# A change to a kernel

A Trainium2 kernel in raw Bass. Each change is traced through the code before it is run; then its result is given, and at the end why.

## The inputs

From the reference program:

~~~python
D_MODEL = 1024
BATCH = 1
SEQ = 256
DEPTH = 4
N_MIXERS = 3
N_MLA_LAYERS = (DEPTH + 2) // 3
N_SWA_LAYERS = (DEPTH + 1) // 3
N_FOX_LAYERS = DEPTH // 3
BLOCK = 128
NEG_INF = -1e30
RMS_EPS = 1e-6
LN_EPS = 1e-5
DEEPNORM_ALPHA = (2 * DEPTH) ** 0.25
DEEPNORM_BETA = (8 * DEPTH) ** -0.25
MLA_HEADS = 16
MLA_NOPE_DIM = 64
MLA_ROPE_DIM = 32
MLA_V_DIM = 64
MLA_Q_RANK = 384
MLA_KV_RANK = 256
ROPE_THETA = 10000.0
MLA_WIDTH = MLA_HEADS * MLA_V_DIM
MLA_IN = MLA_Q_RANK + MLA_KV_RANK + MLA_ROPE_DIM + MLA_WIDTH
SWA_Q_HEADS = 16
SWA_KV_HEADS = 4
SWA_GROUP = SWA_Q_HEADS // SWA_KV_HEADS
SWA_HEAD_DIM = 64
WINDOW = 128
SWA_WIDTH = SWA_Q_HEADS * SWA_HEAD_DIM
SWA_KV_WIDTH = SWA_KV_HEADS * SWA_HEAD_DIM
SWA_IN = 2 * SWA_WIDTH + 2 * SWA_KV_WIDTH
FOX_HEADS = 16
FOX_HEAD_DIM = 64
FOX_WIDTH = FOX_HEADS * FOX_HEAD_DIM
FOX_IN = 4 * FOX_WIDTH + FOX_HEADS
DEPTH_2 = 1
POOL_WINDOWS = (2, 4, 8, 16)
POOL_GROUPS = len(POOL_WINDOWS)
POOL_WIDTH = D_MODEL // 2
EPS = 1e-6
def setup_inputs(seed=0):
    out = dict(first_inputs(seed))
    for name, value in second_inputs(seed + 1).items():
        if name != "x":
            out[name + "_2"] = value
    return out
def setup_inputs(seed=0):
    import zlib
    import numpy as np
    out = dict(_drawn_inputs(seed))
    spreads = {}
    factors = {'mla_q_norm': 8.0,
     'mla_kv_norm': 8.0,
     'swa_sinks': 8.0,
     'b_ada_2': 4.449,
     'norm_mix_g_2': 8.0,
     'pool_scale_2': 3.227,
     'norm_ffn_g_2': 23.878,
     'norm_final_g_2': 7.813}
    for name, (base, spread) in spreads.items():
        noise = np.random.default_rng([zlib.crc32(name.encode()), seed]).standard_normal(out[name].shape)
        drawn = base * np.exp(spread * noise) if base else spread * noise
        out[name] = jnp.asarray(drawn.astype(out[name].dtype))
    for name, factor in factors.items():
        out[name] = (out[name] * factor).astype(out[name].dtype)
    return out
~~~

## The kernel

This version passes the check below. Parts that the changes do not touch are left out, as marked.

~~~python
import concourse.bass as bass
import numpy as np
from concourse import mybir
from contextlib import ExitStack
F32 = mybir.dt.float32
F32R = mybir.dt.float32r
U32 = mybir.dt.uint32
ALU = mybir.AluOpType
ACT = mybir.ActivationFunctionType
AX = mybir.AxisListType
P = 128
S = 256
B = S // P
D = 1024
KD = D // P
DEPTH = 4
ALPHA = float((2 * DEPTH) ** 0.25)
LN_EPS = 1e-5
RMS_EPS = 1e-6
NEG = -1e30
HEADS = 16
HD = 64
Q_RANK, KV_RANK, ROPE = 384, 256, 32
MLA_DK = HD + ROPE
MLA_IN = Q_RANK + KV_RANK + ROPE + D
LATENT = Q_RANK + KV_RANK
MLA_GATE = LATENT + ROPE
SWA_KV = 4
SWA_GROUP = HEADS // SWA_KV
WINDOW = 128
MOBA_HEADS = 8
AW = MOBA_HEADS * HD
ROT = HD // 4
POOL_WINDOWS = (2, 4, 8, 16)
PG = len(POOL_WINDOWS)
PEER_HEADS = 8
GT = 4
NKEYS = 128
TOPK = 16
HK = PEER_HEADS * TOPK
COLS = 512
CK = 4
CHUNK = CK * COLS
PIECE = CHUNK // 2
PACE = 15
PK = CK // 2
RAW = 2
RING = 4
PAIRS = 2
ARENA = NKEYS * S
X_TOK = 22528
REST = X_TOK + B * D
KEPT = [("ident", P), ("iota", NKEYS), ("zeros", P)]
TABLES = KEPT + [("causal", 384), ("band", 384), ("dist", 384), ("tri", P), ("ones", P),
                 ("mcos", 32), ("msin", 32), ("bcos", 16), ("bsin", 16), ("headrow", HEADS)]
KEPT_W = sum(n for _, n in KEPT)
TABLE_W = sum(n for _, n in TABLES)
def rope_table(theta, dim, fn):
    inv = (np.float32(theta) ** (-np.arange(0, dim, 2, dtype=np.float32) / np.float32(dim))).astype(np.float32)
    ang = np.arange(S, dtype=np.float32)[:, None] * inv[None, :]
    return fn(ang).astype(np.float32).reshape(B, P, dim // 2).transpose(1, 0, 2).reshape(P, -1)
def tables():
    i = np.arange(P)[:, None]
    j = np.arange(P)[None, :]
    own = np.where(j <= i, 0.0, NEG)
    prev = np.where(j > i, 0.0, NEG)
# ... lines 67 to 71 left out
    parts = {
        "ident": np.eye(P), "causal": np.concatenate([own, zero, own], 1),
        "band": np.concatenate([own, prev, own], 1), "dist": np.concatenate([i - j, i - j + WINDOW, i - j], 1),
        "iota": np.broadcast_to(j, (P, P)), "tri": (i <= j) * 1.0, "ones": np.ones((P, P)),
        "mcos": rope_table(10000.0, ROPE, np.cos), "msin": rope_table(10000.0, ROPE, np.sin),
        "bcos": rope_table(500000.0, ROT, np.cos), "bsin": rope_table(500000.0, ROT, np.sin),
# ... lines 78 to 80 left out
def forget_rows():
    rows = np.zeros((P, 2, S), np.float32)
    for r in (0, HD):
        rows[r:r + HEADS, 0] = 1.0
        rows[r + 32:r + 32 + HEADS, 1] = 1.0
    return rows.reshape(P, 2 * S)
def pool_bands():
    out = np.zeros((PG, S, S), np.float32)
    for g, w in enumerate(POOL_WINDOWS):
        for t in range(S):
            lo = max(t + 1 - w, 0)
            out[g, lo:t + 1, t] = np.float32(1.0) / np.float32(min(t + 1, w))
            out[g, t, t] -= 1.0
    return np.ascontiguousarray(out.reshape(PG, B, P, S).transpose(2, 1, 0, 3)).reshape(P, B * PG * S)
class Unit:
    def __init__(self, plan, kind, dst, how, ktiles=KD, cols=COLS, pieces=0, k0=0, col0=0, tiles=4, width=P, pair=None):
        self.kind, self.dst, self.how = kind, dst, how
        self.ktiles, self.cols, self.pieces, self.k0, self.col0 = ktiles, cols, pieces, k0, col0
        self.tiles, self.width = tiles, width
        self.n = len(plan)
        self.pair = self.n % PAIRS if pair is None else pair
        last = plan[-1].count if plan else {"act": 0, "dve": 0}
        self.count = dict(last)
# ... lines 104 to 116 left out
def build(nc, x_in, stream, table_in, bands_in, ln_in, mla_norm_in, sinks_in, wf_in, bf_in, c_in, bada_in, g2_in,
          pool_w_in, pool_scale_in, aug_in, keys_in, x_spill, gate_spill, out):
    n_chunks = stream.shape[0]
    with ExitStack() as ctx:
        def sb(name, shape, dt=F32):
            return ctx.enter_context(nc.sbuf_tensor(name, shape, dt))
        def sem(name):
            return ctx.enter_context(nc.semaphore(name))
# ... lines 125 to 134 left out
        scratch = sb("scratch", [P, 6 * 384])
# ... lines 136 to 151 left out
        banks = ctx.enter_context(nc.psum_tensor("banks", [P, 8, COLS], F32))
        def const(name):
            names = [n for n, _ in TABLES]
            a = sum(n for _, n in TABLES[:names.index(name)])
            n = dict(TABLES)[name]
            if a < KEPT_W:
                return kept[:, a:a + n]
            return arena[:, REST + a - KEPT_W:REST + a - KEPT_W + n]
        def cut(at, *dims):
            n = int(np.prod(dims))
            v = arena[:, at:at + n]
            if len(dims) == 1:
                return v
            names = "abc"[:len(dims)]
            spec = {names[k]: dims[k] for k in range(1, len(dims))}
            return v.rearrange(f"p ({' '.join(names)}) -> p {' '.join(names)}", **spec)
        def bank_of(unit, part):
            return banks[:, 2 * unit.pair + part, :]
        ident = const("ident")
        x_tok = cut(X_TOK, B, D)
        ln_gb = cut(28928, 2, D)
# ... lines 173 to 179 left out
        moba = dict(mod=cut(0, 6, D), h=cut(6144, B, D), u=cut(8192, B, AW), q=cut(9216, B, AW), k=cut(10240, B, AW),
# ... lines 181 to 183 left out
                    bands=cut(29184, B, PG, S))
        peer = dict(h=cut(6144, B, D), qT=cut(8192, 2 * PEER_HEADS, S), keys=cut(12288, 2 * PEER_HEADS * NKEYS),
                    scores=cut(28672, B, 2 * PEER_HEADS, NKEYS), pick=cut(22528, B, 3, HK),
                    cand=cut(24576, PEER_HEADS, TOPK * TOPK), eq=cut(26624, PEER_HEADS, TOPK * TOPK))
        top = [scratch[:, 512 * n:512 * (n + 1)] for n in range(3)]
# ... lines 189 to 193 left out
        cpf = cut(24064, 2, HK)
        hidx = scratch[:, 1536:2304].rearrange("p (a t) -> p a t", a=3)
        hot1 = scratch[:, 0:512].rearrange("p (k t n) -> p k t n", k=2, t=GT)
        hot2 = scratch[:, 512:1536].rearrange("p (k t n) -> p k t n", k=2, t=GT)
        backT, x_end, gate2, final_gain, y_end = cut(0, KD, S), cut(2048, B, D), cut(4096, D), cut(5120, D), cut(6144, B, D)
        hidden = arena[:, :].rearrange("p (n t) -> p n t", t=S)
        plan = []
        def turn_units(dstT, tiles, width=P, how=COPY2, t_at=0):
            found = []
            for t0 in range(0, tiles, 4):
                n = min(4, tiles - t0)
                cuts = [(t_at + t0, t_at + t0 + min(n, 2))] + ([(t_at + t0 + 2, t_at + t0 + n)] if n > 2 else [])
                dst = [cut if dstT is None else dstT[0:width, cut[0]:cut[1]] for cut in cuts]
                found.append(Unit(plan, "turn", dst, how[:len(dst)], col0=t0, tiles=n, width=width))
            return found
        def split_turn_units(tiles, t_at=0):
            return turn_units(None, tiles, how=SPLIT2, t_at=t_at)
        def token_units(dst, width, how=COPY2, pieces=4, **k):
            return [Unit(plan, "token", [dst[:, b, c:min(c + COLS, width)] for b in range(B)], how,
                         cols=min(COLS, width - c), pieces=pieces, **k) for c in range(0, width, COLS)]
        def feature_units(dst, tiles, how=COPY2):
            return [Unit(plan, "feature", [dst[:, t:t + 2], dst[:, t + 2:t + 4]], how, pieces=4) for t in range(0, tiles, 4)]
        def residual_units():
            return [Unit(plan, "token", [x_tok[:, b, c:c + COLS] for b in range(B)],
                         [("dve", "residual")] * 2, pieces=4) for c in range(0, D, COLS)]
        layers = []
        for l in range(DEPTH):
            kind = ("mla", "swa", "fox")[l % 3]
            L = dict(kind=kind, l=l)
# ... lines 223 to 236 left out
            else:
# ... lines 238 to 242 left out
                L["cum"] = [Unit(plan, "own", [cum[:, :, :]], [("dve", "copy")])]
                L["cumT"] = [Unit(plan, "own", [None], [("dve", "cumT")])]
                L["oT"] = split_turn_units(KD)
            L["out"] = residual_units()
            layers.append(L)
        M = dict(kind="moba", l=DEPTH)
# ... lines 249 to 253 left out
        M["k"] = token_units(moba["k"], AW)
        M["v"] = token_units(moba["v"], AW)
        M["gates"] = token_units(moba["gates"], 2 * D, SIGM2)
        M["diffT"] = [Unit(plan, "own", [moba["diffT"][:, 0:2], moba["diffT"][:, 2:4]], COPY2)]
        M["mixT"] = [Unit(plan, "own", [(0, 2), (2, 4)], [("both", "pool_scale")] * 2)]
        M["qT"] = turn_units(moba["qT"], 4)
        M["kT"] = turn_units(moba["kT"], 4)
        M["oT"] = split_turn_units(4, t_at=4)
        M["pool"] = [Unit(plan, "token", [moba["m"][:, b, c * COLS:(c + 1) * COLS] for b in range(B)], [("dve", "gate_pool")] * 2,
                          ktiles=4, pieces=2, col0=c) for c in range(2)]
        M["attn"] = [Unit(plan, "token", [moba["m"][:, b, c * COLS:(c + 1) * COLS] for b in range(B)], [("dve", "gate_attn")] * 2,
                          ktiles=4, pieces=2, k0=4, col0=c) for c in range(2)]
        M["mT"] = split_turn_units(KD)
        M["out"] = [Unit(plan, "token", [x_tok[:, b, c:c + COLS] for b in range(B)], [("dve", "gate1")] * 2, col0=c, pieces=4)
                    for c in range(0, D, COLS)]
        E = {}
        E["hT"] = split_turn_units(KD)
        E["q"] = feature_units(peer["qT"], 2 * PEER_HEADS)
        E["scores"] = [Unit(plan, "own", [peer["scores"][:, b, 4 * j:4 * j + 4] for b in range(B)], COPY2) for j in range(4)]
        E["pick"] = [Unit(plan, "turn", [hidx[:, 0:2], hidx[:, 2:3]], COPY2, tiles=3, pair=3)]
        x_loaded, tables_loaded, ln_loaded, norm_loaded = sem("x_loaded"), sem("tables_loaded"), sem("ln_loaded"), sem("norm_loaded")
        spilled, keys_loaded, end_loaded = sem("spilled"), sem("keys_loaded"), sem("end_loaded")
        piece_hi, piece_lo, hidden_hi, hidden_lo = sem("piece_hi"), sem("piece_lo"), sem("hidden_hi"), sem("hidden_lo")
        fox_loaded, moba_loaded, g2_loaded, aug_loaded = sem("fox_loaded"), sem("moba_loaded"), sem("g2_loaded"), sem("aug_loaded")
        chunk_landed = [sem(f"chunk_landed{s}") for s in range(RAW)]
        piece_used, unit_full = sem("piece_used"), sem("unit_full")
        evac_act, evac_dve = sem("evac_act"), sem("evac_dve")
        x_ready = sem("x_ready")
        ln_used = sem("ln_used")
        dve_order, act_order = sem("dve_order"), sem("act_order")
        var_ready, dev_ready = sem("var_ready"), sem("dev_ready")
        squares_ready, latent_ready, gate_silu = sem("squares_ready"), sem("latent_ready"), sem("gate_silu")
        q_roped, k_built = sem("q_roped"), sem("k_built")
        scores_full, scores_taken, max_ready = sem("scores_full"), sem("scores_taken"), sem("max_ready")
        probs_ready, probsT_full, probsT_ready = sem("probs_ready"), sem("probsT_full"), sem("probsT_ready")
        out_full, out_taken = sem("out_full"), sem("out_taken")
        f_abs, f_exp, f_log, aug_ready, aug_used = sem("f_abs"), sem("f_exp"), sem("f_log"), sem("aug_ready"), sem("aug_used")
        c_silu, c_rep, h_ready, merged_ready = sem("c_silu"), sem("c_rep"), sem("h_ready"), sem("merged_ready")
        eps_ready = sem("eps_ready")
        shifted_ready, exp_ready, pick_ready = sem("shifted_ready"), sem("exp_ready"), sem("pick_ready")
        a_taken = sem("a_taken")
        wf_split = sem("wf_split")
        hot_ready, g_full, g_taken = sem("hot_ready"), sem("g_full"), sem("g_taken")
        v_full, back_copied, back_full, rms_ready, stored = sem("v_full"), sem("back_copied"), sem("back_full"), sem("rms_ready"), sem("stored")
        pool_dma = sem("pool_dma")
        evac_sem = {"act": evac_act, "dve": evac_dve}
        def wait_full(eng, unit):
            if unit.pieces:
                eng.wait_ge(piece_used, unit.pieces_done)
            else:
                eng.wait_ge(unit_full, unit.fulls)
        def wait_put(eng, units):
            for e in ("act", "dve"):
                counts = [part[e] for u in units for part in u.part_count if e in part]
                if counts:
                    eng.wait_ge(evac_sem[e], max(counts))
        block = ctx.enter_context(nc.Block())
        n_pieces = 2 * n_chunks
        FIRST_U = n_pieces - 2 * NKEYS
        FIRST_V = n_pieces - NKEYS
        HALF = NKEYS // 2
        @block.sync
        def _(sp):
            sp.dma_start(x_tok, x_in.rearrange("(b p) d -> p b d", p=P)).then_inc(x_loaded, 16)
            sp.dma_start(kept[:, :], table_in[:, 0:KEPT_W]).then_inc(tables_loaded, 16)
            for s in range(RAW):
                sp.dma_start(raw[:, s], stream[s]).then_inc(chunk_landed[s], 16)
            sp.dma_start(arena[:, REST:REST + TABLE_W - KEPT_W], table_in[:, KEPT_W:]).then_inc(tables_loaded, 16)
            with sp.Fori(1, n_chunks // RAW) as turn:
                for s in range(RAW):
                    sp.wait_ge(piece_lo, 2 * RAW * turn - 2 * RAW + 2 * s + 2)
                    sp.dma_start(raw[:, s], stream[RAW * turn + s]).then_inc(chunk_landed[s], 16)
            for b in range(B):
                sp.wait_ge(rms_ready, b + 1)
                sp.dma_start(out[b * P:(b + 1) * P, :], y_end[:, b]).then_inc(stored, 16)
            sp.wait_ge(stored, 16 * B)
        @block.gpsimd
        def _(pool):
            def load(dst, src, signal):
                pool.dma_start(dst, src).then_inc(signal, 16)
            def rows(src):
                return src.partition_broadcast(P)
            load(mla["g"], rows(mla_norm_in[0]), norm_loaded)
            load(ln_gb.rearrange("p a n -> p (a n)"), rows(ln_in[0]), ln_loaded)
            load(sink[:, :], rows(sinks_in), fox_loaded)
# ... lines 339 to 356 left out
            pool.wait_ge(merged_ready, 1)
            load(peer["keys"], keys_in, keys_loaded)
            pool.wait_ge(x_ready, DEPTH + 1)
            pool.dma_start(x_spill, x_tok).then_inc(spilled, 16)
# ... lines 361 to 367 left out
        def _(pe):
            piece = [0]
            def bank_free(unit):
                if unit.n >= PAIRS and unit.pair < PAIRS:
                    wait_put(pe, [plan[unit.n - PAIRS]])
            def take_piece():
                pe.wait_ge(piece_lo, piece[0] + 1)
                s = piece[0] % RING
                return [w[:, s].rearrange("p (k n) -> p k n", n=COLS) for w in (w_hi, w_lo)]
            def drop_piece(mm):
                piece[0] += 1
                mm.then_inc(piece_used, 1)
            def parts_product(out, stationary, moving, first, last, **k):
                pe.matmul(out, stationary[0], moving[0], start=first, stop=False, **k)
                pe.matmul(out, stationary[0], moving[1], start=False, stop=False, **k)
                return pe.matmul(out, stationary[1], moving[0], start=False, stop=last, **k)
# ... lines 384 to 411 left out
            def turn(unit, src):
                bank_free(unit)
                for t in range(unit.tiles):
                    for b in range(B):
                        c = (unit.col0 + t) * unit.width
                        mm = pe.transpose(bank_of(unit, t // 2)[0:unit.width, (t % 2) * S + b * P:(t % 2) * S + (b + 1) * P],
                                          src[:, b, c:c + unit.width], ident)
                mm.then_inc(unit_full, 1)
# ... lines 420 to 438 left out
                def turn_probs(h):
                    g = g0 + h
                    pe.wait_ge(probs_ready, g + 1)
                    if g >= 1:
                        pe.wait_ge(probsT_ready, g)
                    for c in range(3):
                        mm = pe.transpose(banks[:, 6, c * P:(c + 1) * P], probs[:, g % 2, c * P:(c + 1) * P], ident)
                    mm.then_inc(probsT_full, 1)
                def outputs(h):
                    g = g0 + h
                    pe.wait_ge(probsT_ready, g + 1)
                    if g >= 1:
                        pe.wait_ge(out_taken, g)
                    o = banks[:, 7, 0:2 * HD]
                    pt = probsT[:, g % 2]
                    pe.matmul(o[:, 0:HD], pt[:, 0:P], v(h, 0), start=True, stop=True, skip_group_check=True)
                    pe.matmul(o[:, HD:2 * HD], pt[:, P:2 * P], v(h, 0), start=False, stop=False, skip_group_check=True)
                    pe.matmul(o[:, HD:2 * HD], pt[:, 2 * P:3 * P], v(h, 1), start=False, stop=True,
                              skip_group_check=True).then_inc(out_full, 1)
# ... lines 458 to 467 left out
            for L in layers:
# ... lines 469 to 493 left out
                elif L["kind"] == "swa":
                    for u in L["q"] + L["kv"] + L["gate"]:
                        project(u)
                    wait_put(pe, L["q"] + L["kv"])
                    def half(h):
                        return HD * (h // SWA_GROUP % 2)
                    attention(HEADS,
                              lambda h: attn["qT"][half(h):half(h) + HD, h // 8 * 4 + h % 4],
                              lambda h: attn["kT"][half(h):half(h) + HD, h // 8],
                              lambda h, b: attn["v"][:, b, HD * (h // SWA_GROUP):HD * (h // SWA_GROUP + 1)])
                    o = attn["o"]
                else:
# ... lines 506 to 519 left out
                    o2 = bank_of(unit, 0)
                    pe.matmul(o2[:, 0:HEADS], const("tri"), forget[:, 0], start=True, stop=True, skip_group_check=True)
                    pe.matmul(o2[:, HEADS:2 * HEADS], const("ones"), forget[:, 0], start=False, stop=False, skip_group_check=True)
                    pe.matmul(o2[:, HEADS:2 * HEADS], const("tri"), forget[:, 1], start=False, stop=True,
                              skip_group_check=True).then_inc(unit_full, 1)
                    wait_put(pe, [unit])
# ... lines 526 to 614 left out
            def first_table(j, s):
                pe.wait_ge(piece_lo, FIRST_U + j + s + 1)
                pe.wait_ge(a_taken, j + s + 1)
                w = [x[:, s].rearrange("p (k n) -> p k n", n=P) for x in (w_hi, w_lo)]
                for k in range(KD):
                    mm = parts_product(banks[:, s, 0:S], [x[:, k] for x in w], [xT_hi[:, k], xT_lo[:, k]], k == 0, k == KD - 1)
                mm.then_inc(piece_used, 1)
            def gates(m, s):
                pe.wait_ge(hot_ready, m + s + 1)
                pe.wait_ge(g_taken, m + s + 1)
                for t in range(GT):
                    mm = pe.matmul(banks[:, 4 + s % 2, t * HALF:(t + 1) * HALF], hot2[:, s % 2, t], hot1[:, s % 2, t],
                                   start=(t == 0), stop=True, skip_group_check=True)
                mm.then_inc(g_full, 1)
            def second_table(j, s):
                pe.wait_ge(piece_lo, FIRST_V + j + s + 1)
                pe.wait_ge(hidden_lo, j + s + 1)
                for d in range(KD):
                    mm = parts_product(banks[:, d // 2, (d % 2) * S:(d % 2 + 1) * S],
                                       [x[:, s, d * P:(d + 1) * P] for x in (w_hi, w_lo)], [xT_hi[:, s], xT_lo[:, s]],
                                       False, False, skip_group_check=True)
                mm.then_inc(piece_used, 1)
# ... lines 637 to 645 left out
            with pe.Fori(0, HALF // RING) as i:
                for s in range(RING):
                    first_table(RING * i + HALF, s)
                    gates(RING * i, s)
            pe.wait_ge(a_taken, NKEYS + RING)
            for q in range(4):
                for half in range(2):
# ... lines 653 to 668 left out
        def _(act):
            order = [0]
            def link(ins):
                order[0] += 1
                ins.then_inc(act_order, 1)
                act.wait_ge(act_order, order[0])
            done = [0]
            def split_piece(p, s):
                act.wait_ge(chunk_landed[s // 2], 4 * p + 16)
                act.activation(w_hi[:, s], raw[:, s // 2, (s % 2) * PIECE:(s % 2 + 1) * PIECE], ACT.Copy).then_inc(piece_hi, 1)
            def split_ahead(unit):
                while done[0] < unit.pieces_done + RING:
                    if done[0] >= RING:
                        act.wait_ge(piece_used, done[0] - RING + 1)
                    split_piece(done[0] // RING * RING, done[0] % RING)
                    done[0] += 1
            def evacuate(unit):
                split_ahead(unit)
                evacuate_only(unit)
            def evacuate_only(unit):
                for part, (engine, how) in enumerate(unit.how):
                    if engine == "dve":
                        continue
                    wait_full(act, unit)
                    dst = unit.dst[part]
                    if how == "split":
                        dst = xT_hi[:, dst[0]:dst[1]]
                    if how == "pool_scale":
                        for t in range(2):
                            ins = act.activation(xT_hi[:, dst[0] + t], bank_of(unit, part)[:, t * S:(t + 1) * S], ACT.Copy,
                                                 scale=moba["ps"][:, dst[0] + t:dst[0] + t + 1])
                        ins.then_inc(evac_act, 1)
                        continue
                    n = int(np.prod(dst.shape[1:]))
                    src = bank_of(unit, part)[0:dst.shape[0], 0:n]
                    if len(dst.shape) == 3:
                        src = src.rearrange("p (a n) -> p a n", a=dst.shape[1])
                    fn = {"copy": ACT.Copy, "split": ACT.Copy, "silu": ACT.Silu, "sigmoid": ACT.Sigmoid}[how]
                    act.activation(dst, src, fn).then_inc(evac_act, 1)
# ... lines 708 to 731 left out
            def deviation(n, scale, eps, src):
                act.wait_ge(var_ready, n)
                act.activation(small[:, 0:B], src, ACT.Sqrt, bias=small[:, eps:eps + 1], scale=scale).then_inc(dev_ready, 1)
# ... lines 735 to 772 left out
            def mean_square(x):
                for b in range(B):
                    ins = act.activation(moba["h"][:, b], x[:, b], ACT.Square, accum_out=small[:, 8 + b:9 + b])
                    if b == 0:
                        link(ins)
                link(ins)
                act.activation(small[:, 0:B], small[:, 8:8 + B], ACT.Sqrt, bias=small[:, 5:6], scale=1.0 / D).then_inc(dev_ready, 1)
# ... lines 780 to 790 left out
            def gelu(j, s):
                act.wait_ge(piece_used, FIRST_U + j + s + 1)
                split_piece(FIRST_U + j + RING, s)
                act.activation(hidden[:, bass.ds(j + s, 1)].rearrange("p a t -> p (a t)"), banks[:, s, 0:S],
                               ACT.Gelu).then_inc(a_taken, 1)
            def split_hidden(j, s):
                act.activation(xT_hi[:, s], hidden[:, bass.ds(j + s, 1)].rearrange("p a t -> p (a t)"), ACT.Copy).then_inc(hidden_hi, 1)
            def refill(j, s, pieces, rows):
                act.wait_ge(piece_used, FIRST_V + j + s + 1)
                if pieces:
                    split_piece(FIRST_V + j + RING, s)
                if rows:
                    split_hidden(j + RING, s)
# ... lines 804 to 837 left out
        def _(dve):
            order = [0]
            def link(ins):
                order[0] += 1
                ins.then_inc(dve_order, 1)
                dve.wait_ge(dve_order, order[0])
            def note(ins):
                order[0] += 1
                ins.then_inc(dve_order, 1)
            def settle():
                dve.wait_ge(dve_order, order[0])
            done = [0]
            def split_rest(s):
                dve.tensor_tensor(w_lo[:, s], raw[:, s // 2, (s % 2) * PIECE:(s % 2 + 1) * PIECE], w_hi[:, s].bitcast(F32),
                                  ALU.subtract).then_inc(piece_lo, 1)
            def split_next():
                dve.wait_ge(piece_hi, done[0] + 1)
                split_rest(done[0] % RING)
                done[0] += 1
            def evacuate(unit):
                while done[0] < unit.pieces_done + RING:
                    split_next()
                evacuate_only(unit)
            def evacuate_only(unit):
                for part, (engine, how) in enumerate(unit.how):
                    if engine == "act":
                        continue
                    wait_full(dve, unit)
                    dst = unit.dst[part]
                    bank = bank_of(unit, part)
                    if engine == "both":
                        dve.wait_ge(evac_act, unit.part_count[part]["act"])
                        lo, hi = dst
                        if how == "split":
                            ins = dve.tensor_tensor(xT_lo[:, lo:hi], bank[:, 0:(hi - lo) * S].rearrange("p (a n) -> p a n", a=hi - lo),
                                                    xT_hi[:, lo:hi].bitcast(F32), ALU.subtract)
                        else:
                            for t in range(2):
                                ins = dve.scalar_tensor_tensor(out=xT_lo[:, lo + t], in0=bank[:, t * S:(t + 1) * S],
                                                               scalar=moba["ps"][:, lo + t:lo + t + 1],
                                                               in1=xT_hi[:, lo + t].bitcast(F32), op0=ALU.mult, op1=ALU.subtract)
                        ins.then_inc(evac_dve, 1)
                        continue
                    if how == "cumT":
                        dve.wait_ge(aug_loaded, 16)
                        for r in (0, HD):
                            dve.tensor_scalar(aug[r + 32:r + 32 + HEADS, 0], bank[0:HEADS, 0:S], 8.0, None, ALU.mult)
                            ins = dve.tensor_scalar(aug[r:r + HEADS, 1], bank[0:HEADS, 0:S], -8.0, None, ALU.mult)
                        ins.then_inc(evac_dve, 1)
                        continue
                    n = int(np.prod(dst.shape[1:]))
                    src = bank[0:dst.shape[0], 0:n]
                    if len(dst.shape) == 3:
                        src = src.rearrange("p (a n) -> p a n", a=dst.shape[1])
                    if how == "copy":
                        ins = dve.tensor_copy(dst, src)
                    elif how == "residual":
                        ins = dve.scalar_tensor_tensor(out=dst, in0=dst, scalar=ALPHA, in1=src, op0=ALU.mult, op1=ALU.add)
                    elif how == "add_bias":
                        ins = dve.tensor_tensor(dst, src, bf[:, :].unsqueeze(1).broadcast_to([P, B, HEADS]), ALU.add)
                    elif how == "add":
                        ins = dve.tensor_tensor(dst, src, dst, ALU.add)
                    elif how == "gate_pool":
                        c = unit.col0 * COLS
                        ins = dve.tensor_tensor(dst, src, moba["gates"][:, part, c:c + COLS], ALU.mult)
                    elif how == "gate_attn":
                        dve.wait_ge(evac_dve, unit.part_count[part]["dve"] - 1)
                        c = D + unit.col0 * COLS
                        link(dve.tensor_tensor(gated[:, 0], src, moba["gates"][:, part, c:c + COLS], ALU.mult))
                        ins = dve.tensor_tensor(dst, dst, gated[:, 0], ALU.add)
                    elif how == "gate1":
                        dve.wait_ge(evac_dve, unit.part_count[part]["dve"] - 1)
                        link(dve.tensor_tensor(gated[:, 0], src, moba["mod"][:, 2, unit.col0:unit.col0 + COLS], ALU.mult))
                        ins = dve.tensor_tensor(dst, dst, gated[:, 0], ALU.add)
                    ins.then_inc(evac_dve, 1)
            heads_done = [0]
            gated = s_sb[:, :, :].rearrange("p a n -> p (a n)")[:, 0:COLS].unsqueeze(1)
            def attention(heads, kind, scale, o, gate):
                g0 = heads_done[0]
                def scale_mask(h):
                    g = g0 + h
                    bias = const("causal")
                    if kind == "fox":
# ... lines 921 to 923 left out
                        dve.tensor_scalar(attn["aug"][r:r + 48, h % 2], aug[r:r + 48, 0], const("headrow")[r:r + 48, h:h + 1], None,
                                          ALU.mult).then_inc(aug_ready, 1)
                    if kind == "swa":
                        link(dve.scalar_tensor_tensor(out=attn["bias"][:, h % 2], in0=const("dist"),
# ... lines 928 to 965 left out
            def rotate(x1, x2, cos, sin, tmp, last):
                note(dve.tensor_tensor(tmp[0], x1, cos, ALU.mult))
                note(dve.tensor_tensor(tmp[1], x2, sin, ALU.mult))
                note(dve.tensor_tensor(tmp[2], x2, cos, ALU.mult))
                link(dve.tensor_tensor(tmp[3], x1, sin, ALU.mult))
                note(dve.tensor_tensor(x1, tmp[0], tmp[1], ALU.subtract))
                ins = dve.tensor_tensor(x2, tmp[2], tmp[3], ALU.add)
                link(ins)
                if last is not None:
                    dve.sem_inc(last, 1)
            root = [0]
            def inverse_root():
                root[0] += 1
                dve.wait_ge(dev_ready, root[0])
                link(dve.reciprocal(small[:, 2:4], small[:, 0:2]))
            def layer_norm(l):
# ... lines 982 to 992 left out
                for b in range(B):
                    note(dve.scalar_tensor_tensor(out=x_tok[:, b], in0=x_tok[:, b], scalar=mean_var[:, b, 0:1], in1=ln_gb[:, 0],
                                                  op0=ALU.subtract, op1=ALU.mult))
                settle()
                for b in range(B):
                    ins = dve.scalar_tensor_tensor(out=x_tok[:, b], in0=x_tok[:, b], scalar=small[:, 2 + b:3 + b],
                                                   in1=ln_gb[:, 1], op0=ALU.mult, op1=ALU.add)
                    note(ins)
                settle()
                dve.sem_inc(ln_used, 1)
                dve.sem_inc(x_ready, 1)
            def modulate(h, gain, scale, shift):
                inverse_root()
                link(dve.scalar_tensor_tensor(out=scale, in0=scale, scalar=1.0, in1=gain, op0=ALU.add, op1=ALU.mult))
                for b in range(B):
                    note(dve.scalar_tensor_tensor(out=h[:, b], in0=x_tok[:, b], scalar=small[:, 2 + b:3 + b], in1=scale,
                                                  op0=ALU.mult, op1=ALU.mult))
                settle()
                for b in range(B):
                    ins = dve.tensor_tensor(h[:, b], h[:, b], shift, ALU.add)
                ins.then_inc(h_ready, 1)
# ... lines 1014 to 1016 left out
            dve.wait_ge(fox_loaded, 48)
            note(dve.tensor_scalar(neg_sink[:, :], sink[:, :], -1.0, None, ALU.mult))
            link(dve.tensor_copy(wf_hi[:, :, :], wf[:, :, :]))
            dve.tensor_tensor(wf_lo[:, :, :], wf[:, :, :], wf_hi[:, :, :].bitcast(F32), ALU.subtract).then_inc(wf_split, 1)
            for L in layers:
# ... lines 1022 to 1024 left out
                if L["kind"] == "mla":
# ... lines 1026 to 1030 left out
                    for b in range(B):
                        for a, (lo, hi) in enumerate(((0, Q_RANK), (Q_RANK, LATENT))):
                            note(dve.scalar_tensor_tensor(out=mla["h"][:, b, lo:hi], in0=mla["h"][:, b, lo:hi],
                                                          scalar=small[:, 12 + 2 * a + b:13 + 2 * a + b],
                                                          in1=mla["g"][:, lo:hi], op0=ALU.mult, op1=ALU.mult))
                    settle()
                    dve.sem_inc(latent_ready, 1)
                    wait_put(dve, L["w_in"])
                    for b in range(B):
                        kr = mla["h"][:, b, LATENT:MLA_GATE]
                        rotate(kr[:, 0:16], kr[:, 16:32], const("mcos")[:, 16 * b:16 * b + 16], const("msin")[:, 16 * b:16 * b + 16],
                               [mla["tmp"][:, t, 0] for t in range(4)], None)
                    for u in L["cT"] + L["q_up"] + L["kv_up"]:
                        evacuate(u)
                    wait_put(dve, L["q_up"])
                    for b in range(B):
                        qh = mla["q"][:, b].rearrange("p (h d) -> p h d", d=MLA_DK)
                        cos = const("mcos")[:, 16 * b:16 * b + 16].unsqueeze(1).broadcast_to([P, HEADS, 16])
                        sin = const("msin")[:, 16 * b:16 * b + 16].unsqueeze(1).broadcast_to([P, HEADS, 16])
                        rotate(qh[:, :, HD:HD + 16], qh[:, :, HD + 16:], cos, sin, [mla["tmp"][:, t] for t in range(4)],
                               q_roped if b == B - 1 else None)
                    wait_put(dve, L["kv_up"])
                    for b in range(B):
                        kh = mla["k"][:, b].rearrange("p (h d) -> p h d", d=MLA_DK)
                        kv = mla["kv"][:, b].rearrange("p (h d) -> p h d", d=2 * HD)
                        note(dve.tensor_copy(kh[:, :, 0:HD], kv[:, :, 0:HD]))
                        note(dve.tensor_copy(kh[:, :, HD:], mla["h"][:, b, LATENT:MLA_GATE].unsqueeze(1).broadcast_to([P, HEADS, ROPE])))
                    settle()
                    dve.sem_inc(k_built, 1)
# ... lines 1060 to 1068 left out
                else:
                    evacuate(L["f"][0])
                    wait_put(dve, L["f"])
                    note(dve.tensor_scalar(forget_t[:, 0], forget[:, :, :], 0.0, None, ALU.min))
                    link(dve.tensor_scalar(forget_t[:, 1], forget[:, :, :], -1.0, None, ALU.mult))
                    dve.tensor_tensor(forget_t[:, 1], forget_t[:, 1], forget[:, :, :], ALU.max).then_inc(f_abs, 1)
                    for u in L["q"] + L["k"] + L["v"] + L["gate"]:
# ... lines 1076 to 1097 left out
            for name, signal in (("q", q_roped), ("k", k_built)):
                wait_put(dve, M[name])
                for b in range(B):
                    xh = moba[name][:, b].rearrange("p (h d) -> p h d", d=HD)
                    cos = const("bcos")[:, 8 * b:8 * b + 8].unsqueeze(1).broadcast_to([P, MOBA_HEADS, 8])
                    sin = const("bsin")[:, 8 * b:8 * b + 8].unsqueeze(1).broadcast_to([P, MOBA_HEADS, 8])
                    rotate(xh[:, :, 0:8], xh[:, :, 8:16], cos, sin, [moba["tmp"][:, t] for t in range(4)],
                           signal if b == B - 1 else None)
            for u in M["qT"] + M["kT"]:
                evacuate(u)
            attention(MOBA_HEADS, "moba", HD ** -0.5, moba["o"], None)
            for u in M["oT"]:
                evacuate(u)
# ... lines 1111 to 1130 left out
            def pace(ops):
                paced[0] += ops
                while paced[0] >= PACE and done[0] < FIRST_U + RING + HALF:
                    paced[0] -= PACE
                    split_next()
            iota16 = const("iota")[:, 0:TOPK]
            for b in range(B):
                J = 2 * PEER_HEADS
# ... lines 1139 to 1164 left out
                full = [P, PEER_HEADS, TOPK, TOPK]
                link(dve.tensor_tensor(square, halves[:, :, 0].unsqueeze(3).broadcast_to(full),
                                       halves[:, :, 1].unsqueeze(2).broadcast_to(full), ALU.add))
                pace(22)
                for lo in (0, 8):
                    for h in range(PEER_HEADS):
                        note(dve.max(cv[:, b, h, lo:lo + 8], cand[:, h]))
                        pace(3)
                    settle()
                    for h in range(PEER_HEADS):
                        note(dve.max_index(ci[:, b, h, lo:lo + 8], cv[:, b, h, lo:lo + 8], cand[:, h]))
                        pace(3)
                    settle()
                    if lo == 0:
                        for h in range(PEER_HEADS):
                            note(dve.match_replace(cand[:, h], cv[:, b, h, 0:8], cand[:, h], -3.0e38))
                            pace(3)
                        settle()
                wide = [P, PEER_HEADS, TOPK]
                dve.tensor_tensor(peer_exp[:, b], cv[:, b], cv[:, b, :, 0:1].broadcast_to(wide), ALU.subtract).then_inc(shifted_ready, 1)
                flat = ci[:, b].rearrange("p h k -> p (h k)")
                note(dve.tensor_scalar(cpart[:, 0], flat, 4, None, ALU.logical_shift_right))
                link(dve.tensor_scalar(cpart[:, 1], flat, 15, None, ALU.bitwise_and))
                link(dve.tensor_copy(cpf, cpart))
                eq = peer["eq"].rearrange("p h (k a) -> p h k a", k=TOPK)
                for side in range(2):
                    at = cpf[:, side].rearrange("p (h k) -> p h k", k=TOPK)
                    link(dve.tensor_tensor(eq, at.unsqueeze(3).broadcast_to(full),
                                           iota16.unsqueeze(1).unsqueeze(1).broadcast_to(full), ALU.is_equal))
                    pace(22)
                    link(dve.tensor_tensor(eq, eq, index_halves[:, :, side].unsqueeze(2).broadcast_to(full), ALU.mult))
                    pace(22)
                    link(dve.tensor_reduce(peer["pick"][:, b, side].rearrange("p (h k) -> p h k", k=TOPK), eq, AX.X, ALU.add))
                    pace(22)
            while done[0] < FIRST_U + RING + HALF:
                split_next()
            for b in range(B):
                wide = [P, PEER_HEADS, TOPK]
                dve.wait_ge(exp_ready, b + 1)
                link(dve.tensor_reduce(small[:, 16 + 8 * b:24 + 8 * b], peer_exp[:, b], AX.X, ALU.add))
                link(dve.reciprocal(small[:, 16 + 8 * b:24 + 8 * b], small[:, 16 + 8 * b:24 + 8 * b]))
                dve.tensor_tensor(peer["pick"][:, b, 2].rearrange("p (h k) -> p h k", k=TOPK), peer_exp[:, b],
                                  small[:, 16 + 8 * b:24 + 8 * b].unsqueeze(2).broadcast_to(wide), ALU.mult).then_inc(pick_ready, 1)
            for u in E["pick"]:
                evacuate_only(u)
            wait_put(dve, E["pick"])
            def one_hot(half, t0, s):
                for t in range(GT):
                    dve.tensor_scalar(hot1[:, s % 2, t], const("iota")[:, half * HALF:(half + 1) * HALF],
                                      hidx[:, 0, bass.ds(t0 + t, 1)], hidx[:, 2, bass.ds(t0 + t, 1)], ALU.is_equal, ALU.mult)
                for t in range(GT):
                    ins = dve.tensor_scalar(hot2[:, s % 2, t], const("iota"), hidx[:, 1, bass.ds(t0 + t, 1)], None, ALU.is_equal)
                ins.then_inc(hot_ready, 1)
            def gate_hidden(half, m, s):
                dve.wait_ge(g_full, half * HALF + m + s + 1)
                mine = hidden[:, half * HALF:(half + 1) * HALF, bass.ds(GT * m + GT * s, GT)]
                dve.tensor_tensor(mine, mine, banks[:, 4 + s % 2, 0:GT * HALF].rearrange("p (t n) -> p n t", t=GT),
                                  ALU.mult).then_inc(g_taken, 1)
            def rest_of_piece(p, s):
                dve.wait_ge(piece_hi, p + s + 1)
                split_rest(s)
            def rest_of_hidden(j, s):
                dve.wait_ge(hidden_hi, j + s + 1)
                dve.tensor_tensor(xT_lo[:, s], hidden[:, bass.ds(j + s, 1)].rearrange("p a t -> p (a t)"), xT_hi[:, s].bitcast(F32),
                                  ALU.subtract).then_inc(hidden_lo, 1)
            def gate_half(half, first_piece, rows):
                def step(i, s, more, ahead):
                    rest_of_piece(first_piece + RING * i + RING, s)
                    if ahead:
                        rest_of_hidden(RING * i + RING, s)
                    if more:
                        one_hot(half, GT * RING * i + GT * s + GT, s + 1)
                    gate_hidden(half, RING * i, s)
                one_hot(half, 0, 0)
                with dve.Fori(0, HALF // RING - 1) as i:
                    for s in range(RING):
                        step(i, s, True, rows)
                for s in range(RING):
                    step(HALF // RING - 1, s, s < RING - 1, False)
            dve.sem_inc(g_taken, 2)
            dve.wait_ge(a_taken, HALF + RING)
            gate_half(0, FIRST_U + HALF, False)
            dve.wait_ge(a_taken, NKEYS + RING)
            for s in range(RING):
                rest_of_hidden(0, s)
            gate_half(1, FIRST_V, True)
            for s in range(RING):
                rest_of_hidden(HALF, s)
            with dve.Fori(0, HALF // RING - 1) as i:
                for s in range(RING):
                    rest_of_piece(FIRST_V + HALF + RING * i + RING, s)
                    rest_of_hidden(RING * i + HALF + RING, s)
            dve.wait_ge(piece_used, n_pieces)
            dve.tensor_copy(backT[:, 4:8], banks[:, 2:4].rearrange("p q (a t) -> p (q a) t", a=2)).then_inc(back_copied, 1)
            dve.wait_ge(end_loaded, 48)
            for b in range(B):
                dve.wait_ge(back_full, b + 1)
                flat = banks[:, 4 + 2 * b:6 + 2 * b].rearrange("p q n -> p (q n)")
                link(dve.tensor_tensor(y_end[:, b], flat, gate2, ALU.mult))
                link(dve.tensor_tensor(x_end[:, b], x_end[:, b], y_end[:, b], ALU.add))
            dve.sem_inc(x_ready, 1)
            inverse_root()
            for b in range(B):
                dve.scalar_tensor_tensor(out=y_end[:, b], in0=x_end[:, b], scalar=small[:, 2 + b:3 + b], in1=final_gain,
                                         op0=ALU.mult, op1=ALU.mult).then_inc(rms_ready, 1)
def lay_out(a):
    chunks = []
    def product(w, tiles=KD, cols=None):
        n = w.shape[1]
        for c in range(0, n, COLS):
            for k in range(0, tiles, CK):
                piece = np.zeros((P, CK, COLS), np.float32)
                part = w[k * P:min(k + CK, tiles) * P, c:c + COLS]
                piece[:, 0:part.shape[0] // P, 0:part.shape[1]] = part.reshape(-1, P, part.shape[1]).transpose(1, 0, 2)
                chunks.append(piece)
    def latent_up(w):
        for c in range(0, w.shape[1], 2 * COLS):
            chunks.append(w[:, c:c + 2 * COLS].reshape(2, P, 2, COLS).transpose(1, 2, 0, 3).reshape(P, CK, COLS))
    def mla_weights(j):
        product(a["mla_w_in"][j])
        product(a["mla_w_q_up"][j], 3)
        latent_up(a["mla_w_kv_up"][j])
        product(a["mla_w_out"][j])
# ... lines 1288 to 1303 left out
    product(a["peer_wq_2"][0])
    u = a["peer_u_2"][0].reshape(NKEYS // 2, 2, NKEYS, KD, P).transpose(0, 4, 1, 3, 2).reshape(-1, P, CK, COLS)
    v = a["peer_v_2"][0].reshape(NKEYS // 2, 2, NKEYS, D).transpose(0, 2, 1, 3).reshape(-1, P, CK, COLS)
    return np.concatenate([np.stack(chunks), u, v]).reshape(-1, P, CHUNK)
def kernel(**inputs):
# ... lines 1309 to 1311 left out
    arrays = {
# ... lines 1313 to 1325 left out
        "aug_in": forget_rows(),
        "keys_in": a["peer_sub_keys_2"][0].reshape(2 * PEER_HEADS, NKEYS, P).transpose(2, 0, 1).reshape(P, -1),
        "pool_scale_in": a["pool_scale_2"].reshape(PG, P).T,
    }
    arrays = {name: np.ascontiguousarray(value) for name, value in arrays.items()}
    nc = bacc.Bacc("TRN2", target_bir_lowering=False, num_devices=1)
    args = {name: nc.dram_tensor(name, value.shape, F32, kind="ExternalInput").ap() for name, value in arrays.items()}
    out = nc.dram_tensor("out", (1, S, D), F32, kind="ExternalOutput").ap()
    x_spill = nc.dram_tensor("x_spill", (P, B, D), F32, kind="Internal").ap()
    gate_spill = nc.dram_tensor("gate_spill", (P, D), F32, kind="Internal").ap()
# ... lines 1336 to 1339 left out
~~~

## The check

Each version is built for the chip and then run in the instruction-level simulator with its race detector on. The run must end, and the outputs must be finite and agree with the reference within bounds. A version can fail by a data race, a semaphore race, a deadlock, NaN or inf, wrong values, a read of memory that it has not written, or a refusal by the build. The simulator fills memory that was never written with NaN and refuses most reads of bytes that still belong to an earlier tile. The race detector takes semaphore waits and drains, with what follows from them, as order. Queue order serves between TensorE's matmuls and transposes, except in the row-tile case below; on another engine it does not order a compute instruction's write after an earlier compute instruction's read, whatever the distance. It also counts as data races, when nothing orders them, two engines on one PSUM bank and 32-partition quadrant, reads included; two matmuls from different row tiles of one tiling mode into one bank and quadrant; and two Pool instructions in which different Q7 cores both read or both write the same 16 partitions, the cores being counted from each operand's start partition. A wait on an engine's compute instruction covers its earlier compute instructions. Most reads of SBUF or PSUM bytes last written under another tensor's name are refused, padding included.

## Change 1, to the kernel above

~~~diff
--- before.py
+++ after.py
@@ -1209,12 +1209,13 @@
                 evacuate_only(u)
             wait_put(dve, E["pick"])
             def one_hot(half, t0, s):
-                for t in range(GT):
-                    dve.tensor_scalar(hot1[:, s % 2, t], const("iota")[:, half * HALF:(half + 1) * HALF],
-                                      hidx[:, 0, bass.ds(t0 + t, 1)], hidx[:, 2, bass.ds(t0 + t, 1)], ALU.is_equal, ALU.mult)
-                for t in range(GT):
-                    ins = dve.tensor_scalar(hot2[:, s % 2, t], const("iota"), hidx[:, 1, bass.ds(t0 + t, 1)], None, ALU.is_equal)
-                ins.then_inc(hot_ready, 1)
+                picks = [hidx[:, side, bass.ds(t0, GT)].unsqueeze(2) for side in range(3)]
+                mine = [P, GT, HALF]
+                keys = const("iota").unsqueeze(1)
+                dve.tensor_tensor(hot2[:, s % 2], keys.broadcast_to([P, GT, NKEYS]), picks[1].broadcast_to([P, GT, NKEYS]), ALU.is_equal)
+                link(dve.tensor_tensor(hot1[:, s % 2], keys[:, :, half * HALF:(half + 1) * HALF].broadcast_to(mine),
+                                       picks[0].broadcast_to(mine), ALU.is_equal))
+                dve.tensor_tensor(hot1[:, s % 2], hot1[:, s % 2], picks[2].broadcast_to(mine), ALU.mult).then_inc(hot_ready, 1)
             def gate_hidden(half, m, s):
                 dve.wait_ge(g_full, half * HALF + m + s + 1)
                 mine = hidden[:, half * HALF:(half + 1) * HALF, bass.ds(GT * m + GT * s, GT)]
@@ -1229,12 +1230,12 @@
                                   ALU.subtract).then_inc(hidden_lo, 1)
             def gate_half(half, first_piece, rows):
                 def step(i, s, more, ahead):
+                    if more:
+                        one_hot(half, GT * RING * i + GT * s + GT, s + 1)
+                    gate_hidden(half, RING * i, s)
                     rest_of_piece(first_piece + RING * i + RING, s)
                     if ahead:
                         rest_of_hidden(RING * i + RING, s)
-                    if more:
-                        one_hot(half, GT * RING * i + GT * s + GT, s + 1)
-                    gate_hidden(half, RING * i, s)
                 one_hot(half, 0, 0)
                 with dve.Fori(0, HALF // RING - 1) as i:
                     for s in range(RING):
~~~

### Trace

1. The hunks, in the diff's order.
 - `one_hot`: eight `tensor_scalar` instructions become three `tensor_tensor` ones. They write `hot2[:, s % 2]` and `hot1[:, s % 2]` in `scratch` and read `const("iota")` and `hidx`. A `link` on `dve_order` is new, and `hot_ready` moves to the last multiply.
 - `step` in `gate_half`: `one_hot` and `gate_hidden` move ahead of `rest_of_piece` and `rest_of_hidden`. This shifts the places where `piece_hi`, `hidden_hi` and `g_full` are waited for, and where `piece_lo`, `hidden_lo` and `g_taken` are raised.

2. Shapes of the new operands. `hot1 = scratch[:, 0:512]` with k=2, t=4 gives n=64, so `hot1[:, s % 2]` is [128, 4, 64], which equals `mine = [P, GT, HALF]`. `hot2` has 1024 columns, so n=128 and its slice is [128, 4, 128], equal to `[P, GT, NKEYS]`. `keys` is [128, 1, 128], and its slice 0:64 or 64:128 broadcasts over t. `hidx[:, side, bass.ds(t0, GT)].unsqueeze(2)` is [128, 4, 1], broadcast over n. The largest t0 is GT·(4·15+2)+4 = 252, so columns 252..255 are the last read and they lie inside the 256.

3. Are the operands legal for the Vector engine? Both inputs lie in SBUF and start at partition 0, in one quadrant, so the different-quadrant hazard in the Trainium skill's VectorE page does not arise. The output is SBUF too. Step-0 broadcasts and a `bass.ds` slice appear elsewhere in this code as Vector operands. The values match as well: equality with iota, then the product with the weight of side 2, is what the old two-op instruction computed.

4. Who writes the bytes read? `hidx` is written by `E["pick"]` evacuation, and `wait_put(dve, E["pick"])` precedes `one_hot`. Its columns 1536..2303 do not meet `hot1` (0..511) or `hot2` (512..1535). `kept` was loaded at the start.

5. Slot reuse against TensorE. `one_hot(..., s + 1)` in step m writes slot (m+1)%2, last read by gates m−1. Step m−1 ended `one_hot` and then ran `gate_hidden`, which waits `g_full >= half * HALF + m` for gates m−1. For m=1, slot 0 was read by gates 0, covered by `g_full >= 1`. For m=4 (i=1, s=0), slot 1 was read by gates 3, covered by `g_full >= 4`. For half 1's opening call, slot 0 was read by gates 62, covered by 63. The order is still there after the move.

6. Can the new order in `step` deadlock? Gates m follow `first_table(RING * i + HALF, s)`, which needs `piece_lo` at FIRST_U+64+m+1. Before `gate_half(0)` the loop `while done[0] < FIRST_U + RING + HALF` has raised it to FIRST_U+68. At step m it is FIRST_U+68+m before this step's `rest_of_piece`, so three are to spare. At m=63 it is FIRST_U+131 against a need of FIRST_U+128.
 For half 1 the count starts at FIRST_V+4 with four `hidden_lo` already raised. `second_table(0, 0)` needs FIRST_V+1 and `hidden_lo` 1. The Fori that interleaves half 1 on TensorE is left out, but a lead of four pieces covers the same step on either side of its gates. No cycle shows here.

7. Are `hot_ready` and its coverage right? It fires on the multiply, the last Vector instruction of the three. By the check's rule a wait on an engine's compute instruction covers its earlier compute instructions, so `hot2`'s write is covered for `gates`. The count remains one per call: 1 opening, then 63 more per half.

8. The remaining place is the `link` between the compare and the multiply. `link` is
 `order[0] += 1`, `ins.then_inc(dve_order, 1)`, `dve.wait_ge(dve_order, order[0])`.
 `order[0]` is a Python integer fixed while the code is traced. Most earlier `one_hot` steps now sit inside `with dve.Fori(0, HALF // RING - 1) as i:`, a runtime loop whose body is traced once. Question: does the wait keep pace with the trips?

9. Run by hand. Let N be `order[0]` after the opening `one_hot(0, 0, 0)`; the semaphore is N there. The body is traced with waits N+1, N+2, N+3, N+4 for s=0..3.
 - Trip i=0: each compare raises the semaphore to exactly N+1 to N+4, and each wait is met only by its own compare.
 - Trip i=1, s=0: the semaphore stands at N+4. The compare will make it N+5, yet the wait asks for N+1, which holds already. It passes at once.
 - Middle trip i=7: the semaphore is N+28 before s=0, and the wait is still N+1.
 - Last trip i=14: N+56 before s=0, again a wait for N+1. After the loop the semaphore is N+60 while `order[0]` is N+4, so the three unrolled tail links wait for N+5 to N+7, also met beforehand.
 Other waits in these loops take the index into their value, such as `half * HALF + m + s + 1` with m = `RING * i`; this one does not.

10. Does anything else order the two instructions from i=1 on? The compare writes `hot1[:, s % 2]`, and the next instruction reads and rewrites the same 256 columns. Nothing stands between them but the stale wait. Queue order does not serve: the VectorE page of the Trainium skill says the DRAIN does not make a same-engine read-after-write safe without a semaphore, and reports stale reads. The check takes only waits and drains as order outside TensorE. So the write and the read of `hot1` are unordered at i=1, s=0.

11. Could the simulator meet something else first? At i=0 all links are exact, so the run gets to i=1 of `gate_half(0)`. Could the same fault be named a semaphore race? All increments of `dve_order` come from one engine in sequence, and the wait is satisfied by an older, ordered increment; what goes unordered is the memory access. Deviating values would need the multiply to outrun the compare, which the race report precedes.

12. Weighing: slots, shapes, counts and the reordered `step` hold. The `link` inside the Fori has a constant target and is stale from the second trip on, on every schedule. The forecast is a data race on `hot1` between the compare and the multiply, both on the Vector engine. A smaller possibility is a builder that treats such a wait in a loop differently, or a semaphore-race label.

Verdict before the run: it fails with a data race (chance of passing: 4 in 100).

### Result

The version failed with a data race.

~~~text
RaceCondition: Single-core race (core 0)
READ(scratch) without proper synchronization with prior op WRITE(scratch) which is DVE instruction #1437, but this READ is only synchronized with DVE instructions through #1432.
Prior Instruction I-10507 : DVE TensorTensor out=[dt.float32@scratch_set+256:[[2304, 128], [1, 256]]] in=[dt.float32@kept_set+128:[[384, 128], [0, 4], [1, 64]], dt.float32@scratch_set:R[DVE_tmp_10512][[2304, 128], [1, 4], [0, 64]]] op=AluOpType.is_equal  update:S[dve_order]++1
Current Instruction I-10515 : DVE TensorTensor out=[dt.float32@scratch_set+256:[[2304, 128], [1, 256]]] in=[dt.float32@scratch_set+256:[[2304, 128], [1, 256]], dt.float32@scratch_set:R[DVE_tmp_10520][[2304, 128], [1, 4], [0, 64]]] op=AluOpType.mult  update:S[hot_ready]++1
~~~

## Trying a fix

Steps 8 to 10 found it. `scratch_set+256` is `hot1[:, 1]`. Compare #1437 is read by the multiply, synchronized only through #1432, five Vector instructions earlier: the preceding step's compare. The repair needs a wait target that advances with each call, across trips, tails and halves.

~~~diff
--- before.py
+++ after.py
@@ -295,4 +295,5 @@
         wf_split = sem("wf_split")
         hot_ready, g_full, g_taken = sem("hot_ready"), sem("g_full"), sem("g_taken")
+        hot_compared = sem("hot_compared")
         v_full, back_copied, back_full, rms_ready, stored = sem("v_full"), sem("back_copied"), sem("back_full"), sem("rms_ready"), sem("stored")
         pool_dma = sem("pool_dma")
@@ -1209,11 +1210,12 @@
                 evacuate_only(u)
             wait_put(dve, E["pick"])
-            def one_hot(half, t0, s):
+            def one_hot(half, t0, s, call):
                 picks = [hidx[:, side, bass.ds(t0, GT)].unsqueeze(2) for side in range(3)]
                 mine = [P, GT, HALF]
                 keys = const("iota").unsqueeze(1)
                 dve.tensor_tensor(hot2[:, s % 2], keys.broadcast_to([P, GT, NKEYS]), picks[1].broadcast_to([P, GT, NKEYS]), ALU.is_equal)
-                link(dve.tensor_tensor(hot1[:, s % 2], keys[:, :, half * HALF:(half + 1) * HALF].broadcast_to(mine),
-                                       picks[0].broadcast_to(mine), ALU.is_equal))
+                dve.tensor_tensor(hot1[:, s % 2], keys[:, :, half * HALF:(half + 1) * HALF].broadcast_to(mine),
+                                  picks[0].broadcast_to(mine), ALU.is_equal).then_inc(hot_compared, 1)
+                dve.wait_ge(hot_compared, call)
                 dve.tensor_tensor(hot1[:, s % 2], hot1[:, s % 2], picks[2].broadcast_to(mine), ALU.mult).then_inc(hot_ready, 1)
             def gate_hidden(half, m, s):
@@ -1232,10 +1234,10 @@
                 def step(i, s, more, ahead):
                     if more:
-                        one_hot(half, GT * RING * i + GT * s + GT, s + 1)
+                        one_hot(half, GT * RING * i + GT * s + GT, s + 1, half * HALF + RING * i + s + 2)
                     gate_hidden(half, RING * i, s)
                     rest_of_piece(first_piece + RING * i + RING, s)
                     if ahead:
                         rest_of_hidden(RING * i + RING, s)
-                one_hot(half, 0, 0)
+                one_hot(half, 0, 0, half * HALF + 1)
                 with dve.Fori(0, HALF // RING - 1) as i:
                     for s in range(RING):
~~~

Each half makes 1 + 60 + 3 = 64 calls, so the targets run 1 to 64 and 65 to 128, each met only by its own compare. `dve_order` no longer moves inside the loop, so its Python count stays exact. The new risks are one more semaphore and one more indexed wait value, whose form is already used for `g_full`. A fault hidden in left-out TensorE or ScalarE lines remains possible but looks unlikely. Chance of passing: 90 in 100.

The patched version passed the check.

The run confirms the indexed wait: the race is gone and no second fault shows, in the simulator, since the patched version was not run on a chip. The patch cures the fault, because each multiply now waits for the compare of its own call. It adds one semaphore and keeps the three wide instructions and the reordered `step`, neither of which was tested alone. No other printed `link` sits in a runtime loop.

## Why change 1 failed

The deciding rule is the check's: outside TensorE only waits and drains, with what follows from them, count as order, and a wait that older increments already satisfy does not cover an instruction issued after them. Before the change a single two-op `tensor_scalar` made each token's part of `hot1`, so no Vector instruction read back another's `hot1`. The VectorE page of the Trainium skill also denies that the DRAIN makes a same-engine read-after-write safe; its measured stale cases between Vector instructions are a [P,1] scalar and a tail read.

The trace in hindsight. The forecast was right, by the real cause. Steps 8 to 10 decided it: the frozen target, N+4 already standing at i=1, s=0, and nothing else between compare and multiply. Recounted, 63 calls after each opening, the last t0 of 252, and FIRST_U+131 against FIRST_U+128 at m=63 all hold. Step 6 rested partly on the left-out TensorE loop for half 1; the patched version keeps the reordered `step`, the broadcast operands and the slot reuse, which settles those doubts for the simulator. Step 12's doubt about a semaphore-race label is settled too.

To carry over. When a helper that waits on a Python-side running count is put inside a runtime loop, compute its wait value for the second trip: unless the target advances with each trip, as with the loop index in it, or the semaphore is reset between trips, an earlier trip's increments already satisfy it.
